# A change to a kernel

A Trainium2 kernel in Tile for eight cores. Each change is traced through the code before it is run; then its result is given, and at the end why.

## The inputs

From the reference program:

~~~python
D_MODEL = 1024
BATCH = 1
SEQ = 1024
DEPTH = 1
CHUNK = 64
Q_BLOCK = 128
PLE_DIM = 256
DEEPNORM_ALPHA = (2 * DEPTH) ** 0.25
DEEPNORM_BETA = (8 * DEPTH) ** -0.25
LN_EPS = 1e-5
RMS_EPS = 1e-6
MIX_WIDTH = D_MODEL
HEAD_DIM = 64
POOL_WIDTH = MIX_WIDTH // 4
POOL_GROUPS = 4
POOL_GROUP_DIM = POOL_WIDTH // POOL_GROUPS
POOL_WINDOWS = (2, 4, 8, 16)
SSD_WIDTH = 3 * MIX_WIDTH // 8
SSD_HEADS = SSD_WIDTH // HEAD_DIM
SSD_GROUPS = 2
SSD_STATE = 128
SSD_CONV = 4
SSD_XBC_WIDTH = SSD_WIDTH + 2 * SSD_GROUPS * SSD_STATE
SB_WIDTH = MIX_WIDTH - POOL_WIDTH - SSD_WIDTH
SB_HEADS = SB_WIDTH // HEAD_DIM
COL_POOL = 0
COL_Z = COL_POOL + POOL_WIDTH
COL_XBC = COL_Z + SSD_WIDTH
COL_DT = COL_XBC + SSD_XBC_WIDTH
COL_Q = COL_DT + SSD_HEADS
COL_K = COL_Q + SB_WIDTH
COL_V = COL_K + SB_WIDTH
IN_COLS = COL_V + SB_WIDTH
D_FF = ((8 * D_MODEL // 3 + 255) // 256) * 256
FFN_CONV = 3
kernel_name = 'hybrid_pool_ssd_stickbreak_deepnorm_trunk'
~~~

The reference program's inputs, by name, type and shape, before any split over the cores:

~~~text
x: bfloat16 [1, 1024, 1024]
p: bfloat16 [1, 1, 1024, 256]
w_in: bfloat16 [1, 1024, 2694]
pool_w: bfloat16 [1, 4, 64, 64]
pool_scale: bfloat16 [1, 256]
ssd_conv_w: bfloat16 [1, 4, 896]
ssd_conv_b: bfloat16 [1, 896]
ssd_dt_bias: bfloat16 [1, 6]
ssd_a_log: bfloat16 [1, 6]
ssd_d: bfloat16 [1, 6]
ssd_norm_w: bfloat16 [1, 384]
w_out: bfloat16 [1, 1024, 1024]
ln1_g: bfloat16 [1, 1024]
ln1_b: bfloat16 [1, 1024]
ffn_w_up: bfloat16 [1, 1024, 5632]
ffn_conv_w: bfloat16 [1, 3, 5632]
ffn_conv_b: bfloat16 [1, 5632]
ffn_w_down: bfloat16 [1, 2816, 1024]
ln2_g: bfloat16 [1, 1024]
ln2_b: bfloat16 [1, 1024]
ple_w_gate: bfloat16 [1, 1024, 1024]
ple_w_proj: bfloat16 [1, 256, 1024]
~~~

## The kernel

This version passes the check below. Parts that the changes do not touch are left out, as marked.

~~~python
from contextlib import ExitStack
import concourse.bass as bass
import concourse.tile as tile
from concourse import mybir
from concourse.libnrt import CoreAddress, get_dma_mask_from_physical, logical_to_physical_core_id
BF = mybir.dt.bfloat16
F32 = mybir.dt.float32
ACT = mybir.ActivationFunctionType
OP = mybir.AluOpType
GROUPS = [list(range(8))]
ALPHA = 2.0 ** 0.25
NEG = -1.0e30
DEP = mybir.DependencyInfo(mybir.DependencyClass.Sync, mybir.DependencyReason.DATA)
_DUMP = ()
def input_shard_spec():
    return {}
def kernel(tc, ins, outs):
    nc = tc.nc
    es = ExitStack()
    ds = bass.ds
    pid_s = nc.sync.partition_id()
    pid_v = nc.vector.partition_id()
    pid_a = nc.scalar.partition_id()
    cst = es.enter_context(tc.sbuf_pool(name="cst", bufs=1))
    wts = es.enter_context(tc.sbuf_pool(name="wts", bufs=1))
    dmp = [0]
    def dump(name, ap, parts=128):
        if name not in _DUMP:
            return
        n = 1
        for d in ap.shape[1:]:
            n *= d
        t = cst.tile([128, 1024], BF, name="dump")
        nc.vector.memset(t[:], 0.0)
        dst = t[0:parts, 0:n]
        names = "abcd"[: len(ap.shape) - 1]
        if len(names) > 1:
            kw = {c: ap.shape[i + 1] for i, c in enumerate(names)}
            dst = dst.rearrange("p (%s) -> p %s" % (" ".join(names), " ".join(names)), **kw)
        nc.vector.tensor_copy(dst, ap)
        nc.sync.dma_start(out=outs[0][0, dmp[0] * 128:(dmp[0] + 1) * 128, :], in_=t[:])
        dmp[0] += 1
    def exchange(out_ap, in_ap, repeat=None, rearrange=None, stream=None):
        with tc.collective(replica_groups=GROUPS, shared_outs=[out_ap], sems=1, stream=stream) as cc:
            inc = cc.remote_dma_broadcast_einops(
                out_ap, in_ap, remote_sem=cc.sems[0], repeat=repeat, rearrange=rearrange)
            cc.wait_inc(cc.sems[0], inc, acquire=[out_ap])
    def after(inst, *earlier):
        for e in earlier:
            tc.add_manual_dep(inst.ins, e.ins.name, DEP, reason="load order")
    pre = []
    def load(out, in_, *gates, depth=3):
        d = nc.sync.dma_start(out=out, in_=in_)
        after(d, *gates)
        if len(pre) >= depth:
            after(d, pre[-depth])
        pre.append(d)
        return d
    x = ins["x"][0]
    win = ins["w_in"][0].rearrange("(k p) c -> p k c", p=128)
    xkv = cst.tile([128, 1024], BF, name="xkv")
    xtok = cst.tile([128, 1024], BF, name="xtok")
    xhal = cst.tile([32, 1024], BF, name="xhal")
    ms = ExitStack()
    ET = mybir.EngineType
    ms.enter_context(tc.manual_schedule(engines={ET.PE, ET.Activation, ET.DVE, ET.Pool, ET.SP}))
    mx = ExitStack()
    mxp = mx.enter_context(tc.sbuf_pool(name="mxp", bufs=1))
    wi = ExitStack()
    wip = wi.enter_context(tc.sbuf_pool(name="wip", bufs=1, side="right"))
    wxa = wip.tile([128, 8, 512], BF, name="wxa")
    wxb = wip.tile([128, 8, 384], BF, name="wxb")
    wdt = wip.tile([128, 8, 6], BF, name="wdt")
    wk = wip.tile([128, 8, 384], BF, name="wk")
    wv = wip.tile([128, 8, 384], BF, name="wv")
    wq = wip.tile([128, 8, 384], BF, name="wq")
    wp = wip.tile([128, 8, 256], BF, name="wp")
    dg = wip.tile([128, 28, 128], BF, name="dg", tag="dgz")
    prmc = cst.tile([28, 128], BF, name="prmc")
    prm = cst.tile([21, 128], BF, name="prm")
    cbr = cst.tile([1, 896], BF, name="cbr")
    hp = cst.tile([128, 3, 6], BF, name="hp")
    pwb = cst.tile([128, 2, 128], BF, name="pwb")
    rows = lambda h: h[:].flatten().rearrange("(t p) -> t p", p=128)
    mhalf = cst.tile([128, 2], F32, name="mhalf")
    nc.vector.memset(mhalf[:], -0.5)
    warm = cst.tile([128, 2], F32, name="warm")
    nc.scalar.activation(warm[:], mhalf[:], ACT.Softplus)
    nc.scalar.dma_start(out=prmc[:], in_=rows(ins["ssd_conv_w"]))
    for i, n in enumerate(("ssd_dt_bias", "ssd_a_log")):
        nc.scalar.dma_start(out=hp[:, i, :], in_=ins[n][0].partition_broadcast(128))
    nc.scalar.dma_start(out=wdt[:], in_=win[:, :, 1536:1542])
    nc.scalar.dma_start(out=cbr[:], in_=ins["ssd_conv_b"][0:1, :])
    nc.sync.dma_start(out=wxa[:, 0:4, :], in_=win[:, 0:4, 640:1152])
    nc.sync.dma_start(out=xtok[0:64, :], in_=x[ds(pid_s * 64, 64), :])
    nc.sync.dma_start(out=xtok[64:128, :], in_=x[ds(pid_s * 64 + 512, 64), :])
    nc.sync.dma_start(out=xhal[0:16, :], in_=x[ds((pid_s * 64 + 1008) % 1024, 16), :])
    nc.sync.dma_start(out=xhal[16:32, :], in_=x[ds(pid_s * 64 + 496, 16), :])
    nc.sync.dma_start(out=wxa[:, 4:8, :], in_=win[:, 4:8, 640:1152])
    nc.sync.dma_start(out=wxb[:], in_=win[:, :, 1152:1536])
    nc.sync.dma_start(out=xkv[:], in_=x[ds(pid_s * 128, 128), :])
# ... lines 102 to 109 left out
    wrm = mxp.tile([128, 512], BF, name="wrm")
    nc.vector.memset(wrm[:], 0.0)
    ident = cst.tile([128, 128], BF, name="ident")
# ... lines 113 to 115 left out
    nones = cst.tile([128, 128], BF, name="nones")
    nc.vector.memset(nones[:], -1.0)
    ones = cst.tile([128, 128], F32, name="ones")
    nc.vector.memset(ones[:], 1.0)
    ahi = 1.1875
    al = cst.tile([128, 2, 128], BF, name="al")
    for i, v in enumerate((ahi, ALPHA - ahi)):
        nc.gpsimd.tensor_scalar(al[:, i, :], ident[:], v, None, OP.mult)
    idh = cst.tile([128, 128], BF, name="idh")
    nc.gpsimd.tensor_scalar(idh[:], ident[:], 0.5, None, OP.mult)
    hrow = cst.tile([1, 128], BF, name="hrow")
    nc.vector.memset(hrow[:], 0.5)
    blk = cst.tile([128, 2], F32, name="blk")
    nc.vector.memset(blk[:], 0.0)
    nc.vector.memset(blk[0:64, 0:1], 1.0)
    nc.vector.memset(blk[64:128, 1:2], 1.0)
    nzt = cst.tile([128, 8], F32, name="nzt")
    nc.vector.memset(nzt[:], 1.0)
    nc.vector.memset(nzt[:, 0:1], 0.0)
    nz = cst.tile([128, 1], F32, name="nz")
    nc.vector.tensor_copy(nz[:], nzt[:, ds(pid_v, 1)])
    iz = cst.tile([128, 1], F32, name="iz")
    nc.vector.tensor_scalar(iz[:], nz[:], -1.0, 1.0, OP.mult, OP.add)
    qz = mxp.tile([128, 3, 2, 128], BF, name="qz")
    nc.vector.memset(qz[0:64, :, 1, :], 0.0)
    nc.vector.memset(qz[64:128, :, 0, :], 0.0)
    hsend = mxp.tile([128, 8, 2, 48], BF, name="hsend")
    nc.vector.memset(hsend[:, 0, 0, :], 0.0)
    acc3 = mxp.tile([128, 768], BF, name="acc3")
    accv = acc3[:].rearrange("p (h c) -> p h c", c=128)
    nc.vector.memset(accv[:, :, 0:64], 0.0)
    m1 = cst.tile([128, 128], F32, name="m1")
# ... lines 148 to 150 left out
    m2 = cst.tile([128, 128], F32, name="m2")
# ... lines 152 to 154 left out
    ngm = cst.tile([128, 128], BF, name="ngm")
# ... lines 156 to 159 left out
    wtab = cst.tile([128, 896], BF, name="wtab")
# ... lines 161 to 163 left out
    ntri = cst.tile([128, 128], BF, name="ntri")
# ... lines 165 to 167 left out
    cnt = cst.tile([128, 2, 64], F32, name="cnt")
# ... lines 169 to 175 left out
    psu = pm.enter_context(tc.psum_pool(name="psu", bufs=2))
    psm = pm.enter_context(tc.psum_pool(name="psm", bufs=3))
    pso = pm.enter_context(tc.psum_pool(name="pso", bufs=1))
    def pt(shape, dt=F32, name="m"):
        return psm.tile(shape, dt, name=name, tag="m")
    def spin(n):
        w = psu.tile([128, 512], F32, name="spin", tag="u")
        for i in range(n):
            nc.tensor.matmul(w[:], lhsT=wrm[:, 0:128], rhs=wrm[:], start=True, stop=True)
# ... lines 185 to 188 left out
    pcc = cst.tile([128, 28], F32, name="pcc")
    nc.vector.tensor_copy(pcc[:], pcv[:])
    dg = wip.tile([128, 28, 128], BF, name="dg", tag="dgz")
# ... lines 192 to 198 left out
    xT = mxp.tile([128, 8, 2, 80], BF, name="xT")
# ... lines 200 to 205 left out
    xTm = mxp.tile([128, 8, 128], BF, name="xTm")
# ... lines 207 to 216 left out
    dtr = mxp.tile([128, 6], F32, name="dtr")
    nc.vector.tensor_add(dtr[:], pdt[:], hp[:, 0, :])
    dt = mxp.tile([128, 6], F32, name="dt")
    nc.scalar.activation(dt[:], dtr[:], ACT.Softplus)
    ea_log = mxp.tile([128, 6], F32, name="ea_log")
# ... lines 222 to 225 left out
    adt = mxp.tile([128, 6], F32, name="adt")
    nc.vector.scalar_tensor_tensor(adt[:], dt[:], -1.0, ea_log[:], OP.mult, OP.mult)
    adt2 = mxp.tile([128, 2, 6], F32, name="adt2")
    for b in range(2):
        nc.vector.tensor_scalar(adt2[:, b, :], adt[:], blk[:, b:b + 1], None, OP.mult)
    adtM = mxp.tile([128, 6, 128], F32, name="adtM", tag="adtM")
    nc.gpsimd.tensor_tensor(adtM[:], m2[:].unsqueeze(1).to_broadcast([128, 6, 128]),
                            adt[:].unsqueeze(2).to_broadcast([128, 6, 128]), OP.mult)
    inv = cst.tile([128, 2, 2, 64], F32, name="inv")
    for t in range(2):
        for hf in range(2):
            w = float((2, 4, 8, 16)[2 * t + hf])
            s = slice(64 * hf, 64 * hf + 64)
            nc.vector.tensor_scalar_min(cnt[s, t, :], cnt[s, t, :], w)
            nc.vector.memset(inv[s, t, :, :], 1.0 / w)
    icnt = cst.tile([128, 2, 64], F32, name="icnt")
# ... lines 242 to 244 left out
    u = mxp.tile([128, 7, 2, 67], BF, name="u")
    for t0, eng in ((0, nc.scalar.copy), (3, nc.vector.tensor_copy), (6, nc.scalar.copy)):
# ... lines 247 to 255 left out
    xkT = mxp.tile([128, 8, 128], BF, name="xkT")
    pxk = [psu.tile([128, 4, 128], BF, name="pxk", tag="u") for i in range(2)]
    for k in range(8):
        nc.tensor.transpose(pxk[k // 4][:, k % 4, :], xkv[:, k * 128:(k + 1) * 128], ident[:])
    nc.vector.tensor_copy(xkT[:, 0:4, :], pxk[0][:])
    nc.scalar.copy(xkT[:, 4:8, :], pxk[1][:])
    pk = pt([128, 3, 128])
    for m in range(3):
        for k in range(8):
            nc.tensor.matmul(pk[:, m, :], lhsT=wk[:, k, m * 128:(m + 1) * 128], rhs=xkT[:, k, :],
                             start=k == 0, stop=k == 7)
    kvs = mxp.tile([128, 768], BF, name="kvs")
    nc.vector.tensor_copy(kvs[:, 0:384].rearrange("p (m q) -> p m q", m=3), pk[:])
    kvE = mxp.tile([128, 8, 768], BF, name="kvE")
    srecv = mxp.tile([128, 8, 108], F32, name="srecv")
    hprev = mxp.tile([128, 8, 2, 48], BF, name="hprev")
    ce = ExitStack()
    cc = ce.enter_context(tc.collective(replica_groups=GROUPS, shared_outs=[kvE[:], srecv[:], hprev[:]], sems=3))
    def send(i, out_ap, in_ap, **kw):
        inc = cc.remote_dma_broadcast_einops(out_ap, in_ap, remote_sem=cc.sems[i], **kw)
        cc.wait_inc(cc.sems[i], inc, acquire=[out_ap])
    th = mxp.tile([128, 7, 128], F32, name="th", tag="th")
    xa = mxp.tile([128, 7, 128], BF, name="xa")
    fl = lambda a: a.rearrange("p t c -> p (t c)")
    for t0, t1 in ((0, 4), (4, 7)):
        pc_ = psu.tile([128, 4, 128], F32, name="pconv", tag="u")
        for t in range(t0, t1):
            for j in range(4):
                nc.tensor.matmul(pc_[:, t - t0, :], lhsT=dg[:, j * 7 + t, :], rhs=u[:, t, :, j:j + 64],
                                 start=j == 0, stop=False)
            nc.tensor.matmul(pc_[:, t - t0, :], lhsT=cbr[0:1, t * 128:(t + 1) * 128], rhs=hrow[:], start=False, stop=True)
        nc.scalar.activation(th[:, t0:t1, :], pc_[:, 0:t1 - t0, :], ACT.Tanh)
        nc.vector.scalar_tensor_tensor(fl(xa[:, t0:t1, :]), fl(th[:, t0:t1, :]), 1.0, fl(pc_[:, 0:t1 - t0, :]),
                                       OP.add, OP.mult)
        if t0 == 0:
            pv = pt([128, 384])
            for k in range(8):
                nc.tensor.matmul(pv[:], lhsT=xkT[:, k, :], rhs=wv[:, k, :], start=k == 0, stop=k == 7)
            kvd = nc.scalar.copy(kvs[:, 384:768], pv[:])
            send(0, kvE[:], kvs[:], repeat="R p f -> S p R f")
    dump("xa", xa[:])
    ptr = pt([128, 5, 128], BF)
    for t in (3, 4, 0, 1, 2):
        nc.tensor.transpose(ptr[:, t, :], xa[:, t, :], ident[:])
    pdd = pt([128, 4, 6])
    nc.tensor.matmul(pdd[:, 0, :], lhsT=m1[:], rhs=adt[:], start=True, stop=True)
    nc.tensor.matmul(pdd[:, 1, :], lhsT=m2[:], rhs=adt[:], start=True, stop=True)
    nc.tensor.matmul(pdd[:, 2:4, :], lhsT=ones[:], rhs=adt2[:], start=True, stop=True)
    dec = mxp.tile([128, 4, 6], F32, name="dec")
    nc.scalar.activation(dec[:], pdd[:], ACT.Exp)
    tot = dec[:, 2:4, :]
    bch = lambda a: a.unsqueeze(2).to_broadcast([128, 6, 64])
    xst = mxp.tile([128, 6, 64], BF, name="xst")
    nc.vector.tensor_copy(xst[:].rearrange("p h c -> p (h c)"), ptr[:, 0:3, :].rearrange("p t c -> p (t c)"))
    btok = mxp.tile([128, 2, 128], BF, name="btok")
    nc.scalar.copy(btok[:], ptr[:, 3:5, :])
    xdt = mxp.tile([128, 6, 64], BF, name="xdt")
    nc.vector.tensor_tensor(xdt[:], xst[:], bch(dt[:]), OP.mult)
    xdd = mxp.tile([128, 6, 64], BF, name="xdd")
    nc.vector.tensor_tensor(xdd[:], xdt[:], bch(dec[:, 0, :]), OP.mult)
    pcb = pt([128, 2, 128])
    for g in range(2):
        nc.tensor.matmul(pcb[:, g, :], lhsT=xa[:, 3 + g, :], rhs=xa[:, 5 + g, :], start=True, stop=True)
    ssend = mxp.tile([128, 8, 108], F32, name="ssend")
    nc.vector.tensor_copy(ssend[:, :, 96:108],
                          tot.rearrange("p b h -> p (b h)").unsqueeze(1).to_broadcast([128, 8, 12]))
    for b in range(2):
        pst = pt([128, 384])
        for g in range(2):
            nc.tensor.matmul(pst[:, g * 192:(g + 1) * 192], lhsT=btok[b * 64:b * 64 + 64, g, :],
                             rhs=xdd[b * 64:b * 64 + 64, 3 * g:3 * g + 3, :].rearrange("p h c -> p (h c)"),
                             start=True, stop=True)
        nc.vector.tensor_copy(
            ssend[:, :, b * 48:b * 48 + 48].rearrange("p s (h c) -> p s h c", h=6),
            pst[:].rearrange("p (h s c) -> p s h c", h=6, s=8))
    send(1, srecv[:], ssend[:], rearrange="R p S f -> S p R f")
    sst = cc.last_trigger
    cbs = mxp.tile([128, 2, 128], BF, name="cbs")
    nc.vector.tensor_copy(cbs[:], pcb[:])
    pq = pt([128, 3, 128])
    for m in range(3):
        for k in range(8):
            nc.tensor.matmul(pq[:, m, :], lhsT=wq[:, k, m * 128:(m + 1) * 128], rhs=xTm[:, k, :],
                             start=k == 0, stop=k == 7)
    nc.scalar.mul(qz[0:64, :, 0, :], pq[0:64, :, :], 0.125)
    nc.vector.tensor_scalar(qz[64:128, :, 1, :], pq[64:128, :, :], 0.125, None, OP.mult)
    wz = wip.tile([128, 8, 384], BF, name="wz", tag="dgz")
    load(wz[:, 0:4, :], win[:, 0:4, 256:640], sst)
    load(wz[:, 4:8, :], win[:, 4:8, 256:640], sst)
    load(wp[:, 0:4, :], win[:, 0:4, 0:256], sst)
    load(wp[:, 4:8, :], win[:, 4:8, 0:256])
    wo = wts.tile([128, 8, 1024], BF, name="wo")
    wosrc = ins["w_out"][0].rearrange("(k p) c -> p k c", p=128)
    for i in range(8):
        load(wo[:, i, :], wosrc[:, i, :])
    wpj = wts.tile([128, 2, 1024], BF, name="wpj")
    for k in range(2):
        load(wpj[:, k, :], ins["ple_w_proj"][0, k * 128:k * 128 + 128, :])
    ptok = cst.tile([128, 256], BF, name="ptok")
    load(ptok[0:64, :], ins["p"][0, 0][ds(pid_s * 64, 64), :])
    load(ptok[64:128, :], ins["p"][0, 0][ds(pid_s * 64 + 512, 64), :])
    wg = wts.tile([128, 8, 1024], BF, name="wg")
# ... lines 358 to 360 left out
    fprm = cst.tile([8, 352], BF, name="fprm")
# ... lines 362 to 367 left out
    wup = wts.tile([128, 8, 2, 352], BF, name="wup")
    upsrc = ins["ffn_w_up"][0].rearrange("(k p) (g c) -> p k g c", p=128, g=2)
    for k in range(0, 8, 2):
        for g in range(2):
            load(wup[:, k:k + 2, g, :], upsrc[:, k:k + 2, g, ds(pid_s * 352, 352)])
    E6 = mxp.tile([128, 6, 128], BF, name="E6")
    G6 = mxp.tile([128, 6, 128], BF, name="G6")
    for g in range(2):
        pde = pt([128, 3, 128])
        nc.tensor.matmul(pde[:], lhsT=m1[:], rhs=adtM[:, 3 * g:3 * g + 3, :], start=True, stop=False)
        nc.tensor.matmul(pde[:], lhsT=ident[:], rhs=ngm[:].unsqueeze(1).to_broadcast([128, 3, 128]),
                         start=False, stop=True)
        nc.scalar.activation(E6[:, 3 * g:3 * g + 3, :], pde[:], ACT.Exp)
    cmask = cst.tile([128, 4, 64], BF, name="cmask")
    for j in range(4):
        nc.vector.tensor_copy(cmask[:, j, :], wtab[:, ds(pid_v * 64 + (384 - 128 * j), 64)])
    for g in range(2):
        nc.vector.tensor_tensor(G6[:, 3 * g:3 * g + 3, :], cbs[:, g, :].unsqueeze(1).to_broadcast([128, 3, 128]),
                                E6[:, 3 * g:3 * g + 3, :], OP.mult)
    xsD = mxp.tile([128, 6, 64], BF, name="xsD")
    nc.vector.tensor_tensor(xsD[:], xst[:], bch(hp[:, 2, :]), OP.mult)
    pprm = pt([128, 21], BF)
    nc.tensor.transpose(pprm[:], prm[:], ident[0:21, 0:21])
    pc = cst.tile([128, 21], F32, name="pc")
    nc.vector.tensor_copy(pc[:], pprm[:])
    units = [(7, 6), (5, 4), (3,), (2,), (1,), (0,)]
    def scores(ps, u):
        if len(u) == 2:
            for s, kb in enumerate(u):
# ... lines 397 to 415 left out
    H = lambda L, s: L[:, s * 384:(s + 1) * 384]
# ... lines 417 to 419 left out
    zt = mxp.tile([128, 384], F32, name="zt")
    zg = mxp.tile([128, 384], F32, name="zg")
    u0 = mxp.tile([128, 2, 2, 80], F32, name="u0")
    gp = nc.gpsimd
    pz = pu = None
    for i, un in enumerate(units):
        ps = psu.tile([128, 768], F32, name="ps", tag="u")
        scores(ps, un)
        kept[i] = ps
        L = mxp.tile([128, 768], BF, name="L%d" % i)
        nc.scalar.activation(L[:], ps[:], ACT.Softplus)
        Ls.append(L)
        if i == 1:
            a5 = mxp.tile([128, 384], BF, name="a5")
            nc.vector.tensor_add(a5[:], H(Ls[0], 0), H(Ls[0], 1))
            a4 = mxp.tile([128, 384], BF, name="a4")
# ... lines 436 to 438 left out
            sdec = mxp.tile([128, 6, 8, 16], F32, name="sdec", tag="th")
            ssta = mxp.tile([128, 6, 8, 16], F32, name="ssta", tag="adtM")
            sout = mxp.tile([128, 6, 8, 16], F32, name="sout")
# ... lines 442 to 450 left out
        if 2 <= i < 5:
            nacc = mxp.tile([128, 768], BF, name="acc%d" % (4 - i))
# ... lines 453 to 476 left out
    po = pso.tile([128, 3, 128], F32, name="po")
    def seg(ps, a, b, lhsT, rhs_of):
        c = a
        while c < b:
            e = min(b, (c // 512 + 1) * 512)
            nc.tensor.matmul(ps[:, c:e], lhsT=lhsT, rhs=rhs_of(c, e), start=False, stop=True, skip_group_check=True)
            c = e
    def weights(i):
# ... lines 485 to 487 left out
        else:
            ps = psu.tile([128, 768], F32, name="ps", tag="u")
# ... lines 490 to 498 left out
        W = wpool.tile([128, 768], BF, name="W")
        nc.scalar.activation(W[:], ps[:], ACT.Exp)
        return W
    def values(i, W, first, last):
        un = units[i]
        for h in range(6):
            o = 64 * (h % 2)
            vl = lambda kb: kvE[:, kb, 384 + h * 64:384 + h * 64 + 64]
            def mm(c0, c1, kb, rhs):
                nc.tensor.matmul(po[o:o + 64, h // 2, c0:c1], lhsT=vl(kb), rhs=rhs,
                                 start=first and h < 2, stop=last, skip_group_check=True)
# ... lines 510 to 514 left out
    mixT = cst.tile([128, 8, 128], BF, name="mixT")
    y1 = mxp.tile([128, 6, 64], F32, name="y1")
    hg = mxp.tile([128, 384], F32, name="hg")
    sq = mxp.tile([128, 384], F32, name="sq")
    ss = mxp.tile([128, 2], F32, name="ss")
    hgn = mxp.tile([128, 384], BF, name="hgn")
    s2 = mxp.tile([128, 2, 2, 80], F32, name="s2")
    s4 = mxp.tile([128, 2, 2, 80], F32, name="s4")
    s8 = mxp.tile([128, 2, 80], F32, name="s8")
    s16 = mxp.tile([128, 2, 80], F32, name="s16")
    pw = mxp.tile([128, 2, 2, 64], F32, name="pw")
    pd = mxp.tile([128, 2, 2, 64], BF, name="pd")
# ... lines 527 to 531 left out
    for t, hf, src in ((0, 0, s2[:, 0]), (0, 1, s4[:, 0]), (1, 0, s8[:]), (1, 1, s16[:])):
# ... lines 533 to 580 left out
    wi.close()
    ltp = es.enter_context(tc.sbuf_pool(name="ltp", bufs=1, side="right", reuse_waits="tile"))
    bc = ltp.tile([128, 2, 1024], BF, name="bc")
    for i, n in enumerate(("ln2_g", "ln2_b")):
        load(bc[:, i, :], ins[n][0].partition_broadcast(128))
    st = cst.tile([128, 2, 6], F32, name="st")
# ... lines 587 to 601 left out
    def ln_scale(st):
        mv = cst.tile([128, 2], F32, name="mv")
        nc.vector.bn_aggr(mv[:], st[:].rearrange("p a b -> p (a b)"))
        rs = cst.tile([128, 1], F32, name="rs")
        nc.vector.tensor_scalar(rs[:], mv[:, 1:2], 1e-5, None, OP.add)
        nc.gpsimd.tensor_tensor(rs[:], rs[:], mhalf[:, 0:1], OP.pow)
        return mv, rs
    pT = cst.tile([128, 2, 128], BF, name="pT")
    pp = pt([128, 2, 128], BF)
    for k in range(2):
        nc.tensor.transpose(pp[:, k, :], ptok[:, k * 128:(k + 1) * 128], ident[:])
    nc.scalar.copy(pT[:], pp[:])
    pj = cst.tile([128, 1024], BF, name="pj")
    ppj = [pt([128, 512]) for n in range(2)]
    for n in range(2):
        for k in range(2):
            nc.tensor.matmul(ppj[n][:], lhsT=pT[:, k, :], rhs=wpj[:, k, n * 512:(n + 1) * 512],
                             start=k == 0, stop=k == 1)
    spin(6)
    mv, rs = ln_scale(st)
    xh = cst.tile([128, 1024], BF, name="xh")
    x1s = cst.tile([128, 8, 128], BF, name="x1s")
    nmr = cst.tile([128, 1], F32, name="nmr")
    nc.vector.tensor_scalar(xh[:, 0:512], pwo[0][:], mv[:, 0:1], rs[:], OP.subtract, OP.mult)
    nc.vector.scalar_tensor_tensor(nmr[:], mv[:, 0:1], -1.0, rs[:], OP.mult, OP.mult)
    nc.scalar.activation(xh[:, 512:1024], pwo[1][:], ACT.Identity, bias=nmr[:], scale=rs[:])
    for n in range(2):
        for hf in range(2):
            pxh = psu.tile([128, 2, 128], BF, name="pxh", tag="u")
# ... lines 631 to 633 left out
            for i, k in enumerate(ks):
                o, src = x1s[:, k, :], pxh[:, i, :]
                if hf:
                    nc.scalar.activation(o, src, ACT.Identity, bias=pc[:, 13 + k:14 + k], scale=pc[:, 5 + k:6 + k])
                else:
                    nc.vector.tensor_scalar(o, src, pc[:, 5 + k:6 + k], pc[:, 13 + k:14 + k], OP.mult, OP.add)
    for n in range(2):
        nc.scalar.copy(pj[:, n * 512:(n + 1) * 512], ppj[n][:])
    dump("x1s", x1s[:])
    ms.close()
    pm.close()
    mx.close()
    fx = es.enter_context(tc.sbuf_pool(name="fx", bufs=1))
    psf = es.enter_context(tc.psum_pool(name="psf", bufs=3))
    psd = es.enter_context(tc.psum_pool(name="psd", bufs=1))
    wdn = [ltp.tile([128, 8, 1024], BF, name="wdn%d" % t) for t in range(2)]
    dsrc = ins["ffn_w_down"][0].rearrange("(r q) c -> r q c", r=8)
    def load_dn(tl, t, *gate):
        n = 128 if t < 2 else 96
        for r in range(0, 8, 2):
            load(tl[0:n, r:r + 2, :], dsrc[r:r + 2, t * 128:t * 128 + n, :].rearrange("r q c -> q r c"),
                 *gate)
    wdn.append(fx.tile([128, 8, 1024], BF, name="wdn2"))
    p1 = psf.tile([128, 3, 8], BF, name="p1", tag="f")
# ... lines 658 to 660 left out
    fc = cst.tile([128, 3, 8], F32, name="fc")
    nc.vector.tensor_copy(fc[:, 0:2, :], p1[:, 0:2, :])
    nc.vector.tensor_copy(fc[0:96, 2, :], p1[0:96, 2, :])
    x1E = fx.tile([128, 2, 8, 4, 128], BF, name="x1E", tag="big")
# ... lines 665 to 668 left out
    x1T = lambda k: x1s[:, k, :]
    sg = fx.tile([128, 1024], F32, name="sg")
    pgt = psf.tile([128, 1024], F32, name="pf", tag="f")
    for n in range(2):
        for k in range(8):
            nc.tensor.matmul(pgt[:, n * 512:(n + 1) * 512], lhsT=x1T(k), rhs=wg[:, k, n * 512:(n + 1) * 512],
                             start=k == 0, stop=k == 7)
    pdn = psd.tile([128, 1024], F32, name="pdn")
    for k in range(8):
        for i in range(2):
            nc.tensor.matmul(pdn[:, k * 128:(k + 1) * 128], lhsT=x1T(k), rhs=al[:, i, :],
                             start=k % 4 == 0 and i == 0, stop=False, skip_group_check=True)
    nc.scalar.activation(sg[:], pgt[:], ACT.Tanh, scale=0.5)
    ple = fx.tile([128, 1024], BF, name="ple")
    nc.vector.scalar_tensor_tensor(ple[:], sg[:], 1.0, pj[:], OP.add, OP.mult)
    cbuf = es.enter_context(tc.sbuf_pool(name="cbuf", bufs=2))
    ffr = []
    for t in range(3):
        n = 128 if t < 2 else 96
        cs = []
        for g in range(2):
            pf = psf.tile([128, 1024], F32, name="pf", tag="f")
# ... lines 691 to 697 left out
            c = cbuf.tile([128, 1024], F32, name="c%d" % g)
# ... lines 699 to 705 left out
        sl = cbuf.tile([128, 1024], F32, name="sl")
        nc.scalar.activation(sl[0:n, :], cs[0][0:n, :], ACT.Silu)
        asd = fx.tile([128, 8, 2, 64], BF, name="asd%d" % t)
# ... lines 709 to 711 left out
        fr = fx.tile([128, 8, 128], BF, name="ffr%d" % t)
        exchange(fr[0:n], asd[0:n].rearrange("p s b c -> p s (b c)"), rearrange="R p S f -> S p R f",
                 stream="a%d" % t)
        ffr.append(fr)
    for n in range(2):
        nc.tensor.matmul(pdn[:, n * 512:(n + 1) * 512], lhsT=idh[:], rhs=ple[:, n * 512:(n + 1) * 512],
                         start=False, stop=False, skip_group_check=True)
    for t in range(3):
        n = 128 if t < 2 else 96
        for hf in range(2):
            for r in range(8):
                nc.tensor.matmul(pdn[:, hf * 512:(hf + 1) * 512], lhsT=ffr[t][0:n, r, :],
                                 rhs=wdn[t][0:n, r, hf * 512:(hf + 1) * 512],
                                 start=False, stop=t == 2 and r == 7, skip_group_check=True)
    st2 = cst.tile([128, 2, 6], F32, name="st2")
    for n in range(2):
        nc.vector.bn_stats(st2[:, n, :], pdn[:, n * 512:(n + 1) * 512])
    mv, rs = ln_scale(st2)
    fin = [fx.tile([128, 512], BF, name="fin%d" % n) for n in range(2)]
    xo = [fx.tile([128, 512], BF, name="xo%d" % n) for n in range(2)]
    nc.vector.tensor_scalar(xo[0][:], pdn[:, 0:512], mv[:, 0:1], rs[:], OP.subtract, OP.mult)
    for n in range(2):
        s = slice(n * 512, (n + 1) * 512)
        if n:
            nc.vector.tensor_scalar(xo[1][:], pdn[:, s], mv[:, 0:1], rs[:], OP.subtract, OP.mult)
        nc.vector.tensor_mul(fin[n][:], xo[n][:], bc[:, 0, s])
        nc.vector.tensor_add(fin[n][:], fin[n][:], bc[:, 1, s])
    finE = [fx.tile([128, 8, 512], BF, name="finE%d" % n) for n in range(2)]
    def store(n, r, src):
        for b in range(2):
            dst = outs[0][0, b * 512:(b + 1) * 512, n * 512:(n + 1) * 512].rearrange("(r i) c -> i r c", r=8)
            nc.sync.dma_start(out=dst[:, r, :], in_=src[b * 64:b * 64 + 64])
    masks = {}
    with tc.collective(replica_groups=GROUPS, shared_outs=[f[:] for f in finE], sems=2, stream="out") as cc:
        for arm in tc.SwitchCoreId([mybir.EngineType.Pool, mybir.EngineType.SP], n=128):
# ... lines 747 to 749 left out
            to = CoreAddress.from_physical(root)
            mask = lambda c: get_dma_mask_from_physical(logical_to_physical_core_id(c, arm.node_id_4), root)
            if rank:
                for n in range(2):
                    cc.remote_dma(finE[n][:, rank, :], fin[n][:], remote_sem=cc.sems[n], pid=to.pnc,
                                  routing_id=to.rid, dma_engine_mask=mask(arm.logical))
            else:
                cc.wait_entry_barrier(synchronizes=[f[:] for f in finE])
                total = sum(bin(mask(base + r)).count("1") for r in range(1, 8))
                for n in range(2):
                    cc.wait_inc(cc.sems[n], total, acquire=[finE[n][:]])
                for n in range(2):
                    store(n, 0, fin[n][:])
                    store(n, slice(1, 8), finE[n][:, 1:8, :])
    es.close()
~~~

## The check

Each version is built for the chip and then run in the instruction-level simulator with its race detector on. The run must end, and the outputs must be finite and agree with the reference within bounds. A version can fail by a data race, a semaphore race, a deadlock, NaN or inf, wrong values, a read of memory that it has not written, or a refusal by the build. The simulator fills memory that was never written with NaN and refuses most reads of bytes that still belong to an earlier tile. Tile gives a tile its slot at its first write; tiles of one tag take their slots in the order in which the code first writes them, while other ready work may be reordered; a deadlock over slots is found when the kernel is built. The race detector takes semaphore waits and drains, with what follows from them, as order. Queue order serves between TensorE's matmuls and transposes, except in the row-tile case below; on another engine it does not order a compute instruction's write after an earlier compute instruction's read, whatever the distance. It also counts as data races, when nothing orders them, two engines on one PSUM bank and 32-partition quadrant, reads included; two matmuls from different row tiles of one tiling mode into one bank and quadrant; and two Pool instructions in which different Q7 cores both read or both write the same 16 partitions, the cores being counted from each operand's start partition. A wait on an engine's compute instruction covers its earlier compute instructions. Most reads of SBUF or PSUM bytes last written under another tensor's name are refused, padding included.

## Change 1, to the kernel above

~~~diff
--- before.py
+++ after.py
@@ -78,7 +78,8 @@
     dg = wip.tile([128, 28, 128], BF, name="dg", tag="dgz")
     prmc = cst.tile([28, 128], BF, name="prmc")
     prm = cst.tile([21, 128], BF, name="prm")
-    cbr = cst.tile([1, 896], BF, name="cbr")
+    cbr = mxp.tile([128, 896], BF, name="cbr")
+    nc.vector.memset(cbr[:], 0.0)
     hp = cst.tile([128, 3, 6], BF, name="hp")
     pwb = cst.tile([128, 2, 128], BF, name="pwb")
     rows = lambda h: h[:].flatten().rearrange("(t p) -> t p", p=128)
@@ -90,7 +91,7 @@
     for i, n in enumerate(("ssd_dt_bias", "ssd_a_log")):
         nc.scalar.dma_start(out=hp[:, i, :], in_=ins[n][0].partition_broadcast(128))
     nc.scalar.dma_start(out=wdt[:], in_=win[:, :, 1536:1542])
-    nc.scalar.dma_start(out=cbr[:], in_=ins["ssd_conv_b"][0:1, :])
+    nc.scalar.dma_start(out=cbr[0:1, :], in_=ins["ssd_conv_b"][0:1, :])
     nc.sync.dma_start(out=wxa[:, 0:4, :], in_=win[:, 0:4, 640:1152])
     nc.sync.dma_start(out=xtok[0:64, :], in_=x[ds(pid_s * 64, 64), :])
     nc.sync.dma_start(out=xtok[64:128, :], in_=x[ds(pid_s * 64 + 512, 64), :])
@@ -123,7 +124,7 @@
         nc.gpsimd.tensor_scalar(al[:, i, :], ident[:], v, None, OP.mult)
     idh = cst.tile([128, 128], BF, name="idh")
     nc.gpsimd.tensor_scalar(idh[:], ident[:], 0.5, None, OP.mult)
-    hrow = cst.tile([1, 128], BF, name="hrow")
+    hrow = cst.tile([128, 128], BF, name="hrow")
     nc.vector.memset(hrow[:], 0.5)
     blk = cst.tile([128, 2], F32, name="blk")
     nc.vector.memset(blk[:], 0.0)
@@ -231,6 +232,9 @@
     adtM = mxp.tile([128, 6, 128], F32, name="adtM", tag="adtM")
     nc.gpsimd.tensor_tensor(adtM[:], m2[:].unsqueeze(1).to_broadcast([128, 6, 128]),
                             adt[:].unsqueeze(2).to_broadcast([128, 6, 128]), OP.mult)
+    cmask = cst.tile([128, 4, 64], BF, name="cmask")
+    for j in range(4):
+        nc.vector.tensor_copy(cmask[:, j, :], wtab[:, ds(pid_v * 64 + (384 - 128 * j), 64)])
     inv = cst.tile([128, 2, 2, 64], F32, name="inv")
     for t in range(2):
         for hf in range(2):
@@ -259,13 +263,6 @@
         nc.tensor.transpose(pxk[k // 4][:, k % 4, :], xkv[:, k * 128:(k + 1) * 128], ident[:])
     nc.vector.tensor_copy(xkT[:, 0:4, :], pxk[0][:])
     nc.scalar.copy(xkT[:, 4:8, :], pxk[1][:])
-    pk = pt([128, 3, 128])
-    for m in range(3):
-        for k in range(8):
-            nc.tensor.matmul(pk[:, m, :], lhsT=wk[:, k, m * 128:(m + 1) * 128], rhs=xkT[:, k, :],
-                             start=k == 0, stop=k == 7)
-    kvs = mxp.tile([128, 768], BF, name="kvs")
-    nc.vector.tensor_copy(kvs[:, 0:384].rearrange("p (m q) -> p m q", m=3), pk[:])
     kvE = mxp.tile([128, 8, 768], BF, name="kvE")
     srecv = mxp.tile([128, 8, 108], F32, name="srecv")
     hprev = mxp.tile([128, 8, 2, 48], BF, name="hprev")
@@ -274,29 +271,6 @@
     def send(i, out_ap, in_ap, **kw):
         inc = cc.remote_dma_broadcast_einops(out_ap, in_ap, remote_sem=cc.sems[i], **kw)
         cc.wait_inc(cc.sems[i], inc, acquire=[out_ap])
-    th = mxp.tile([128, 7, 128], F32, name="th", tag="th")
-    xa = mxp.tile([128, 7, 128], BF, name="xa")
-    fl = lambda a: a.rearrange("p t c -> p (t c)")
-    for t0, t1 in ((0, 4), (4, 7)):
-        pc_ = psu.tile([128, 4, 128], F32, name="pconv", tag="u")
-        for t in range(t0, t1):
-            for j in range(4):
-                nc.tensor.matmul(pc_[:, t - t0, :], lhsT=dg[:, j * 7 + t, :], rhs=u[:, t, :, j:j + 64],
-                                 start=j == 0, stop=False)
-            nc.tensor.matmul(pc_[:, t - t0, :], lhsT=cbr[0:1, t * 128:(t + 1) * 128], rhs=hrow[:], start=False, stop=True)
-        nc.scalar.activation(th[:, t0:t1, :], pc_[:, 0:t1 - t0, :], ACT.Tanh)
-        nc.vector.scalar_tensor_tensor(fl(xa[:, t0:t1, :]), fl(th[:, t0:t1, :]), 1.0, fl(pc_[:, 0:t1 - t0, :]),
-                                       OP.add, OP.mult)
-        if t0 == 0:
-            pv = pt([128, 384])
-            for k in range(8):
-                nc.tensor.matmul(pv[:], lhsT=xkT[:, k, :], rhs=wv[:, k, :], start=k == 0, stop=k == 7)
-            kvd = nc.scalar.copy(kvs[:, 384:768], pv[:])
-            send(0, kvE[:], kvs[:], repeat="R p f -> S p R f")
-    dump("xa", xa[:])
-    ptr = pt([128, 5, 128], BF)
-    for t in (3, 4, 0, 1, 2):
-        nc.tensor.transpose(ptr[:, t, :], xa[:, t, :], ident[:])
     pdd = pt([128, 4, 6])
     nc.tensor.matmul(pdd[:, 0, :], lhsT=m1[:], rhs=adt[:], start=True, stop=True)
     nc.tensor.matmul(pdd[:, 1, :], lhsT=m2[:], rhs=adt[:], start=True, stop=True)
@@ -304,8 +278,59 @@
     dec = mxp.tile([128, 4, 6], F32, name="dec")
     nc.scalar.activation(dec[:], pdd[:], ACT.Exp)
     tot = dec[:, 2:4, :]
+    E6 = mxp.tile([128, 6, 128], BF, name="E6")
+    G6 = mxp.tile([128, 6, 128], BF, name="G6")
+    def block_decays(g):
+        pde = pt([128, 3, 128])
+        nc.tensor.matmul(pde[:], lhsT=m1[:], rhs=adtM[:, 3 * g:3 * g + 3, :], start=True, stop=False)
+        nc.tensor.matmul(pde[:], lhsT=ident[:], rhs=ngm[:].unsqueeze(1).to_broadcast([128, 3, 128]),
+                         start=False, stop=True)
+        nc.scalar.activation(E6[:, 3 * g:3 * g + 3, :], pde[:], ACT.Exp)
+    block_decays(0)
+    kvs = mxp.tile([128, 768], BF, name="kvs")
+    pk = pt([128, 3, 128])
+    for m in range(3):
+        for k in range(8):
+            nc.tensor.matmul(pk[:, m, :], lhsT=wk[:, k, m * 128:(m + 1) * 128], rhs=xkT[:, k, :],
+                             start=k == 0, stop=k == 7)
+    nc.vector.tensor_copy(kvs[:, 0:384].rearrange("p (m q) -> p m q", m=3), pk[:])
+    pv = pt([128, 384])
+    for k in range(8):
+        nc.tensor.matmul(pv[:], lhsT=xkT[:, k, :], rhs=wv[:, k, :], start=k == 0, stop=k == 7)
+    nc.scalar.copy(kvs[:, 384:768], pv[:])
+    send(0, kvE[:], kvs[:], repeat="R p f -> S p R f")
+    kst = cc.last_trigger
+    th = mxp.tile([128, 7, 128], F32, name="th", tag="th")
+    xa = mxp.tile([128, 7, 128], BF, name="xa")
+    fl = lambda a: a.rearrange("p t c -> p (t c)")
+    pcs = []
+    for t0, t1 in ((0, 4), (4, 7)):
+        pc_ = psu.tile([128, 4, 128], F32, name="pconv", tag="u")
+        for t in range(t0, t1):
+            for j in range(4):
+                nc.tensor.matmul(pc_[:, t - t0, :], lhsT=dg[:, j * 7 + t, :], rhs=u[:, t, :, j:j + 64],
+                                 start=j == 0, stop=False)
+            nc.tensor.matmul(pc_[:, t - t0, :], lhsT=cbr[:, t * 128:(t + 1) * 128], rhs=hrow[:], start=False, stop=True)
+        nc.scalar.activation(th[:, t0:t1, :], pc_[:, 0:t1 - t0, :], ACT.Tanh)
+        nc.vector.scalar_tensor_tensor(fl(xa[:, t0:t1, :]), fl(th[:, t0:t1, :]), 1.0, fl(pc_[:, 0:t1 - t0, :]),
+                                       OP.add, OP.mult)
+    dump("xa", xa[:])
+    pq = pt([128, 3, 128])
+    for m in range(3):
+        for k in range(8):
+            nc.tensor.matmul(pq[:, m, :], lhsT=wq[:, k, m * 128:(m + 1) * 128], rhs=xTm[:, k, :],
+                             start=k == 0, stop=k == 7)
+    ptr = pt([128, 5, 128], BF)
+    for t in (0, 1, 2, 3, 4):
+        nc.tensor.transpose(ptr[:, t, :], xa[:, t, :], ident[:])
+    pcb = pt([128, 2, 128])
+    for g in range(2):
+        nc.tensor.matmul(pcb[:, g, :], lhsT=xa[:, 3 + g, :], rhs=xa[:, 5 + g, :], start=True, stop=True)
+    block_decays(1)
+    nc.scalar.mul(qz[0:64, :, 0, :], pq[0:64, :, :], 0.125)
     bch = lambda a: a.unsqueeze(2).to_broadcast([128, 6, 64])
     xst = mxp.tile([128, 6, 64], BF, name="xst")
+    nc.vector.tensor_scalar(qz[64:128, :, 1, :], pq[64:128, :, :], 0.125, None, OP.mult)
     nc.vector.tensor_copy(xst[:].rearrange("p h c -> p (h c)"), ptr[:, 0:3, :].rearrange("p t c -> p (t c)"))
     btok = mxp.tile([128, 2, 128], BF, name="btok")
     nc.scalar.copy(btok[:], ptr[:, 3:5, :])
@@ -313,41 +338,36 @@
     nc.vector.tensor_tensor(xdt[:], xst[:], bch(dt[:]), OP.mult)
     xdd = mxp.tile([128, 6, 64], BF, name="xdd")
     nc.vector.tensor_tensor(xdd[:], xdt[:], bch(dec[:, 0, :]), OP.mult)
-    pcb = pt([128, 2, 128])
-    for g in range(2):
-        nc.tensor.matmul(pcb[:, g, :], lhsT=xa[:, 3 + g, :], rhs=xa[:, 5 + g, :], start=True, stop=True)
     ssend = mxp.tile([128, 8, 108], F32, name="ssend")
-    nc.vector.tensor_copy(ssend[:, :, 96:108],
+    nc.gpsimd.tensor_copy(ssend[:, :, 96:108],
                           tot.rearrange("p b h -> p (b h)").unsqueeze(1).to_broadcast([128, 8, 12]))
-    for b in range(2):
-        pst = pt([128, 384])
+    xsD = mxp.tile([128, 6, 64], BF, name="xsD")
+    def block_states():
+        for b in range(2):
+            pst = pt([128, 384])
+            for g in range(2):
+                nc.tensor.matmul(pst[:, g * 192:(g + 1) * 192], lhsT=btok[b * 64:b * 64 + 64, g, :],
+                                 rhs=xdd[b * 64:b * 64 + 64, 3 * g:3 * g + 3, :].rearrange("p h c -> p (h c)"),
+                                 start=True, stop=True)
+            nc.vector.tensor_copy(
+                ssend[:, :, b * 48:b * 48 + 48].rearrange("p s (h c) -> p s h c", h=6),
+                pst[:].rearrange("p (h s c) -> p s h c", h=6, s=8))
+        send(1, srecv[:], ssend[:], rearrange="R p S f -> S p R f")
         for g in range(2):
-            nc.tensor.matmul(pst[:, g * 192:(g + 1) * 192], lhsT=btok[b * 64:b * 64 + 64, g, :],
-                             rhs=xdd[b * 64:b * 64 + 64, 3 * g:3 * g + 3, :].rearrange("p h c -> p (h c)"),
-                             start=True, stop=True)
-        nc.vector.tensor_copy(
-            ssend[:, :, b * 48:b * 48 + 48].rearrange("p s (h c) -> p s h c", h=6),
-            pst[:].rearrange("p (h s c) -> p s h c", h=6, s=8))
-    send(1, srecv[:], ssend[:], rearrange="R p S f -> S p R f")
-    sst = cc.last_trigger
-    cbs = mxp.tile([128, 2, 128], BF, name="cbs")
-    nc.vector.tensor_copy(cbs[:], pcb[:])
-    pq = pt([128, 3, 128])
-    for m in range(3):
-        for k in range(8):
-            nc.tensor.matmul(pq[:, m, :], lhsT=wq[:, k, m * 128:(m + 1) * 128], rhs=xTm[:, k, :],
-                             start=k == 0, stop=k == 7)
-    nc.scalar.mul(qz[0:64, :, 0, :], pq[0:64, :, :], 0.125)
-    nc.vector.tensor_scalar(qz[64:128, :, 1, :], pq[64:128, :, :], 0.125, None, OP.mult)
+            nc.vector.tensor_tensor(G6[:, 3 * g:3 * g + 3, :], pcb[:, g, :].unsqueeze(1).to_broadcast([128, 3, 128]),
+                                    E6[:, 3 * g:3 * g + 3, :], OP.mult)
+        return cc.last_trigger
+    sst = block_states()
+    nc.gpsimd.tensor_tensor(xsD[:], xst[:], bch(hp[:, 2, :]), OP.mult)
     wz = wip.tile([128, 8, 384], BF, name="wz", tag="dgz")
-    load(wz[:, 0:4, :], win[:, 0:4, 256:640], sst)
-    load(wz[:, 4:8, :], win[:, 4:8, 256:640], sst)
-    load(wp[:, 0:4, :], win[:, 0:4, 0:256], sst)
+    load(wz[:, 0:4, :], win[:, 0:4, 256:640], kst)
+    load(wz[:, 4:8, :], win[:, 4:8, 256:640], kst)
+    load(wp[:, 0:4, :], win[:, 0:4, 0:256], kst)
     load(wp[:, 4:8, :], win[:, 4:8, 0:256])
     wo = wts.tile([128, 8, 1024], BF, name="wo")
     wosrc = ins["w_out"][0].rearrange("(k p) c -> p k c", p=128)
     for i in range(8):
-        load(wo[:, i, :], wosrc[:, i, :])
+        load(wo[:, i, :], wosrc[:, i, :], *((sst,) if i < 3 else ()))
     wpj = wts.tile([128, 2, 1024], BF, name="wpj")
     for k in range(2):
         load(wpj[:, k, :], ins["ple_w_proj"][0, k * 128:k * 128 + 128, :])
@@ -370,22 +390,6 @@
     for k in range(0, 8, 2):
         for g in range(2):
             load(wup[:, k:k + 2, g, :], upsrc[:, k:k + 2, g, ds(pid_s * 352, 352)])
-    E6 = mxp.tile([128, 6, 128], BF, name="E6")
-    G6 = mxp.tile([128, 6, 128], BF, name="G6")
-    for g in range(2):
-        pde = pt([128, 3, 128])
-        nc.tensor.matmul(pde[:], lhsT=m1[:], rhs=adtM[:, 3 * g:3 * g + 3, :], start=True, stop=False)
-        nc.tensor.matmul(pde[:], lhsT=ident[:], rhs=ngm[:].unsqueeze(1).to_broadcast([128, 3, 128]),
-                         start=False, stop=True)
-        nc.scalar.activation(E6[:, 3 * g:3 * g + 3, :], pde[:], ACT.Exp)
-    cmask = cst.tile([128, 4, 64], BF, name="cmask")
-    for j in range(4):
-        nc.vector.tensor_copy(cmask[:, j, :], wtab[:, ds(pid_v * 64 + (384 - 128 * j), 64)])
-    for g in range(2):
-        nc.vector.tensor_tensor(G6[:, 3 * g:3 * g + 3, :], cbs[:, g, :].unsqueeze(1).to_broadcast([128, 3, 128]),
-                                E6[:, 3 * g:3 * g + 3, :], OP.mult)
-    xsD = mxp.tile([128, 6, 64], BF, name="xsD")
-    nc.vector.tensor_tensor(xsD[:], xst[:], bch(hp[:, 2, :]), OP.mult)
     pprm = pt([128, 21], BF)
     nc.tensor.transpose(pprm[:], prm[:], ident[0:21, 0:21])
     pc = cst.tile([128, 21], F32, name="pc")
@@ -611,13 +615,7 @@
     for k in range(2):
         nc.tensor.transpose(pp[:, k, :], ptok[:, k * 128:(k + 1) * 128], ident[:])
     nc.scalar.copy(pT[:], pp[:])
-    pj = cst.tile([128, 1024], BF, name="pj")
-    ppj = [pt([128, 512]) for n in range(2)]
-    for n in range(2):
-        for k in range(2):
-            nc.tensor.matmul(ppj[n][:], lhsT=pT[:, k, :], rhs=wpj[:, k, n * 512:(n + 1) * 512],
-                             start=k == 0, stop=k == 1)
-    spin(6)
+    spin(9)
     mv, rs = ln_scale(st)
     xh = cst.tile([128, 1024], BF, name="xh")
     x1s = cst.tile([128, 8, 128], BF, name="x1s")
@@ -637,12 +635,19 @@
                     nc.scalar.activation(o, src, ACT.Identity, bias=pc[:, 13 + k:14 + k], scale=pc[:, 5 + k:6 + k])
                 else:
                     nc.vector.tensor_scalar(o, src, pc[:, 5 + k:6 + k], pc[:, 13 + k:14 + k], OP.mult, OP.add)
+    pj = cst.tile([128, 1024], BF, name="pj")
+    ppj = [pt([128, 512]) for n in range(2)]
     for n in range(2):
+        for k in range(2):
+            nc.tensor.matmul(ppj[n][:], lhsT=pT[:, k, :], rhs=wpj[:, k, n * 512:(n + 1) * 512],
+                             start=k == 0, stop=k == 1)
         nc.scalar.copy(pj[:, n * 512:(n + 1) * 512], ppj[n][:])
     dump("x1s", x1s[:])
     ms.close()
     pm.close()
     mx.close()
+    ms = ExitStack()
+    ms.enter_context(tc.manual_schedule(engines={ET.PE, ET.Activation, ET.DVE, ET.Pool}))
     fx = es.enter_context(tc.sbuf_pool(name="fx", bufs=1))
     psf = es.enter_context(tc.psum_pool(name="psf", bufs=3))
     psd = es.enter_context(tc.psum_pool(name="psd", bufs=1))
@@ -673,10 +678,10 @@
         for k in range(8):
             nc.tensor.matmul(pgt[:, n * 512:(n + 1) * 512], lhsT=x1T(k), rhs=wg[:, k, n * 512:(n + 1) * 512],
                              start=k == 0, stop=k == 7)
-    pdn = psd.tile([128, 1024], F32, name="pdn")
+    pdn = [psd.tile([128, 512], F32, name="pdn%d" % n) for n in range(2)]
     for k in range(8):
         for i in range(2):
-            nc.tensor.matmul(pdn[:, k * 128:(k + 1) * 128], lhsT=x1T(k), rhs=al[:, i, :],
+            nc.tensor.matmul(pdn[k // 4][:, (k % 4) * 128:(k % 4 + 1) * 128], lhsT=x1T(k), rhs=al[:, i, :],
                              start=k % 4 == 0 and i == 0, stop=False, skip_group_check=True)
     nc.scalar.activation(sg[:], pgt[:], ACT.Tanh, scale=0.5)
     ple = fx.tile([128, 1024], BF, name="ple")
@@ -714,35 +719,39 @@
                  stream="a%d" % t)
         ffr.append(fr)
     for n in range(2):
-        nc.tensor.matmul(pdn[:, n * 512:(n + 1) * 512], lhsT=idh[:], rhs=ple[:, n * 512:(n + 1) * 512],
+        nc.tensor.matmul(pdn[n][:], lhsT=idh[:], rhs=ple[:, n * 512:(n + 1) * 512],
                          start=False, stop=False, skip_group_check=True)
     for t in range(3):
         n = 128 if t < 2 else 96
         for hf in range(2):
             for r in range(8):
-                nc.tensor.matmul(pdn[:, hf * 512:(hf + 1) * 512], lhsT=ffr[t][0:n, r, :],
+                nc.tensor.matmul(pdn[hf][:], lhsT=ffr[t][0:n, r, :],
                                  rhs=wdn[t][0:n, r, hf * 512:(hf + 1) * 512],
                                  start=False, stop=t == 2 and r == 7, skip_group_check=True)
     st2 = cst.tile([128, 2, 6], F32, name="st2")
     for n in range(2):
-        nc.vector.bn_stats(st2[:, n, :], pdn[:, n * 512:(n + 1) * 512])
+        nc.vector.bn_stats(st2[:, n, :], pdn[n][:])
     mv, rs = ln_scale(st2)
-    fin = [fx.tile([128, 512], BF, name="fin%d" % n) for n in range(2)]
-    xo = [fx.tile([128, 512], BF, name="xo%d" % n) for n in range(2)]
-    nc.vector.tensor_scalar(xo[0][:], pdn[:, 0:512], mv[:, 0:1], rs[:], OP.subtract, OP.mult)
-    for n in range(2):
-        s = slice(n * 512, (n + 1) * 512)
-        if n:
-            nc.vector.tensor_scalar(xo[1][:], pdn[:, s], mv[:, 0:1], rs[:], OP.subtract, OP.mult)
-        nc.vector.tensor_mul(fin[n][:], xo[n][:], bc[:, 0, s])
-        nc.vector.tensor_add(fin[n][:], fin[n][:], bc[:, 1, s])
-    finE = [fx.tile([128, 8, 512], BF, name="finE%d" % n) for n in range(2)]
+    nmr = cst.tile([128, 1], F32, name="nmr2")
+    cuts = ((0, 256), (256, 512), (512, 1024))
+    fin = [fx.tile([128, b - a], BF, name="fin%d" % n) for n, (a, b) in enumerate(cuts)]
+    xo = [fx.tile([128, b - a], BF, name="xo%d" % n) for n, (a, b) in enumerate(cuts)]
+    for n, (a, b) in enumerate(cuts):
+        if n < 2:
+            nc.vector.tensor_scalar(xo[n][:], pdn[0][:, a:b], mv[:, 0:1], rs[:], OP.subtract, OP.mult)
+        else:
+            nc.scalar.activation(xo[n][:], pdn[1][:], ACT.Identity, bias=nmr[:], scale=rs[:])
+        nc.vector.tensor_mul(fin[n][:], xo[n][:], bc[:, 0, a:b])
+        nc.vector.tensor_add(fin[n][:], fin[n][:], bc[:, 1, a:b])
+        if n == 0:
+            nc.vector.scalar_tensor_tensor(nmr[:], mv[:, 0:1], -1.0, rs[:], OP.mult, OP.mult)
+    finE = [fx.tile([128, 8, b - a], BF, name="finE%d" % n) for n, (a, b) in enumerate(cuts)]
     def store(n, r, src):
         for b in range(2):
-            dst = outs[0][0, b * 512:(b + 1) * 512, n * 512:(n + 1) * 512].rearrange("(r i) c -> i r c", r=8)
+            dst = outs[0][0, b * 512:(b + 1) * 512, cuts[n][0]:cuts[n][1]].rearrange("(r i) c -> i r c", r=8)
             nc.sync.dma_start(out=dst[:, r, :], in_=src[b * 64:b * 64 + 64])
-    masks = {}
-    with tc.collective(replica_groups=GROUPS, shared_outs=[f[:] for f in finE], sems=2, stream="out") as cc:
+    ms.close()
+    with tc.collective(replica_groups=GROUPS, shared_outs=[f[:] for f in finE], sems=3, stream="out") as cc:
         for arm in tc.SwitchCoreId([mybir.EngineType.Pool, mybir.EngineType.SP], n=128):
             rank = arm.logical % 8
             base = arm.logical - rank
@@ -750,15 +759,19 @@
             to = CoreAddress.from_physical(root)
             mask = lambda c: get_dma_mask_from_physical(logical_to_physical_core_id(c, arm.node_id_4), root)
             if rank:
-                for n in range(2):
+                for n in range(3):
                     cc.remote_dma(finE[n][:, rank, :], fin[n][:], remote_sem=cc.sems[n], pid=to.pnc,
                                   routing_id=to.rid, dma_engine_mask=mask(arm.logical))
             else:
                 cc.wait_entry_barrier(synchronizes=[f[:] for f in finE])
                 total = sum(bin(mask(base + r)).count("1") for r in range(1, 8))
-                for n in range(2):
+                for n in range(3):
                     cc.wait_inc(cc.sems[n], total, acquire=[finE[n][:]])
-                for n in range(2):
-                    store(n, 0, fin[n][:])
-                    store(n, slice(1, 8), finE[n][:, 1:8, :])
+                with tc.manual_schedule(engines={ET.SP}):
+                    store(0, 0, fin[0][:])
+                    store(1, 0, fin[1][:])
+                    store(0, slice(1, 8), finE[0][:, 1:8, :])
+                    store(2, 0, fin[2][:])
+                    store(1, slice(1, 8), finE[1][:, 1:8, :])
+                    store(2, slice(1, 8), finE[2][:, 1:8, :])
     es.close()
~~~

### Trace

**1. The diff, hunk by hunk.**
- `cbr`: from `cst` [1,896] to `mxp` [128,896] BF, with a DVE memset. The ACT-queue DMA now fills row 0.
- `hrow`: [1,128] to [128,128].
- `cmask`: four DVE copies from `wtab`, moved earlier.
- `pk`, `kvs`, the conv loop and `ptr`: removed from the old place. `pdd`/`dec` now come first.
- `E6`, `G6`, `block_decays(0)`: moved earlier, PSUM tag "m".
- `pk`, `pv`, send 0, `kst`, conv, `pq`, `ptr`, `pcb`, `block_decays(1)`: new order, tag "m" (3 slots) and tag "u".
- The `qz` writes follow. The tail of `ssend` and `xsD` go to Pool. `block_states` has two `pst` tiles, send 1, and `G6` read straight from `pcb`. `cbs` is gone.
- Load gates: `kst` for `wz`/`wp`, `sst` for `wo` 0..2.
- `ppj`/`pj` after the `x1s` work; `spin(9)`.
- A second `manual_schedule` without SP. `pdn` is split into two one-bank tiles.
- The tail is cut in three: `fin`, `xo`, `finE`, 3 semaphores, SP stores in manual order.

**2. `cbr` and `hrow`.** The matmul is now `lhsT=cbr[:, t*128:(t+1)*128], rhs=hrow[:]` with K=128. Are rows 1..127 written? `nc.vector.memset(cbr[:], 0.0)` writes all of them, and the DMA on row 0 is a tracked write after it. The sum is 0.5·bias plus 127 products 0·0.5, the same value. `hrow` is memset whole. The storage per partition does not grow, since a one-row tile already reserves its bytes on every partition.

**3. `cmask`.** It reads `wtab`, whose writers are left out but stand at lines 161 to 163, above the new place. For core 0 and j=3 the start is 0. For core 7 and j=0 it is 448+384=832, ending at 896, the width. It stays in bounds.

**4. Size of tag "m".** `pt` always uses `tag="m"` in `psm`, `bufs=3`. `psu` holds two [128,768] F32 tiles of 3072 bytes, two banks each, so 4 banks. `psm` has 3 and `pso` 1. All 8 banks are taken, and "m" has exactly three slots. Call them A, B, C.

**5. First writes of "m", by hand, on PE in code order.**
- `pdd` takes A; its reader is ACT Exp into `dec`.
- `pde` (g=0) takes B; its reader is ACT Exp into `E6[:, 0:3]`.
- `pk` takes C; its reader is the DVE copy to `kvs`.
- `pv` needs A. The `dec` Exp stands earlier on ACT and depends only on `pdd`, so A frees. The reader of `pv` is ACT copy to `kvs[:, 384:768]`.
- `pq` needs B. The E6 Exp for g=0 is earlier on ACT, so B frees. Its readers are `nc.scalar.mul(qz[0:64, :, 0, :], pq[0:64...])` and the DVE `tensor_scalar` into `qz[64:128]`.
- `ptr` needs C. The DVE copy of `pk` is earlier, so C frees. Its readers are `xst` (DVE) and `btok` (ACT).
- `pcb` needs A. The ACT copy of `pv` is earlier, so A frees. Its readers are the two `G6` multiplies inside `block_states`.
- `pde` (g=1), in `block_decays(1)`, needs a fourth slot. A is `pcb`, B is `pq`, C is `ptr`.

**6. Can any of the three be released before `pde` (g=1) is written?** The lines in order are:
`block_decays(1)`
`nc.scalar.mul(qz[0:64, :, 0, :], pq[0:64, :, :], 0.125)`
then the DVE `tensor_scalar` on `pq`, `nc.vector.tensor_copy(xst...)`, `nc.scalar.copy(btok[:], ptr[:, 3:5, :])`.
`block_decays(1)` ends with `nc.scalar.activation(E6[:, 3:6, :], pde[:], ACT.Exp)`, placed on ACT ahead of the `mul`.
- B (`pq`) needs the ACT `mul`, behind that Exp.
- C (`ptr`) needs the ACT `btok` copy, also behind it.
- A (`pcb`) needs the `G6` multiplies, and these follow `pst` matmuls on PE that are behind `pde`.

**7. Could ACT run the `mul` first?** The region is inside `ms.enter_context(tc.manual_schedule(engines={ET.PE, ET.Activation, ET.DVE, ET.Pool, ET.SP}))`, closed only at `ms.close()` much later. ACT and PE are both named, so their code order is kept. The Trainium skill's PSUM page also states that the ScalarE queue is strict FIFO, so the chip does not pass the Exp either. The cycle is: PE matmul into `pde` waits for the release of `pq`; that release waits for ACT `mul`; `mul` stands behind ACT Exp of `pde`; the Exp waits for the matmul.

**8. Did the old order have this?** It had `ptr`, `pdd`, `pcb`, then `pst` 0: `xst` and `btok` had been issued with nothing pending ahead of them that needed `pst`. `pq` followed the `cbs` copy, and both `pde` tiles came after the `qz` writes. No fourth live tile occurred, so the count of three agrees with the earlier code.

**9. Tag "u" in the conv.** `pxk` takes both slots and is read by DVE and ACT before. `pconv` twice reuses them; the Tanh and the DVE op follow each. It closes.

**10. Operands.** Pool `tensor_copy` reads `tot`, a view of `dec` in SBUF; `xsD` on Pool reads `xst` and `hp`, both SBUF. `G6` takes one PSUM input, `pcb`, with `E6` in SBUF. All are legal.

**11. Gates.** `kst` is the send 0 trigger and `sst` the send 1 trigger; both precede the gated loads in code. `wz` shares "dgz" with `dg`, whose last readers are the conv matmuls, earlier on PE.

**12. Tail.** `psf` 3×2 banks plus `pdn0`, `pdn1` is 8 banks. `start` at k=0 and k=4, i=0 opens each bank once. `fin` totals 256+256+512 columns, as before. `nmr2` is written at n=0 and read by ACT at n=2. `wait_inc` runs on three semaphores, one for each `finE`. `ppj` is now created after the `xh` reads and the `x1s` writes, which shortens its life.

**13. Forecast.** Steps 5 to 7 give a slot cycle on tag "m" that is certain under the fixed engine order, and the build looks for it. No other fault was found. The remaining doubt is whether `manual_schedule` binds ACT's order as strictly as its name and its engine set say. A deadlock is expected.

Verdict before the run: it deadlocks (chance of passing: 7 in 100).

### Result

The version deadlocked.

~~~text
concourse.bass_interp.DeadlockException: Deadlock detected!
Tile m_554 (needed by I-555, InstMatmult from kernel.py::285) is waiting for a slot of tag 'm' (without tag= or offset=, a tile's tag is its name) of pool 'psm' (bufs=3); all of that tag's slots are held by m_520, m_545, m_551.
If the tiles on a line above must be live at the same time, raise bufs= for their tag or give some of them another tag.
Core 0, ins I-556, InstMatmult from kernel.py::286 deadlocked waiting for instruction I-555, InstMatmult from kernel.py::285 to start in instruction I-556
Core 0, ins I-557, InstActivation from kernel.py::288 deadlocked waiting for instruction I-556, InstMatmult from kernel.py::286 to complete in instruction I-557
Core 0, ins I-558, InstActivation from kernel.py::330 deadlocked waiting for instruction I-557, InstActivation from kernel.py::288 to start in instruction I-558
Core 0, ins I-560, InstTensorScalarPtr from kernel.py::333 deadlocked waiting for instruction I-558, InstActivation from kernel.py::330 to complete in instruction I-560
Core 0, ins I-561, InstTensorCopy from kernel.py::334 deadlocked waiting for instruction I-560, InstTensorScalarPtr from kernel.py::333 to start in instruction I-561
Core 0, ins I-563, InstTensorCopy from kernel.py::336 deadlocked waiting for instruction I-561, InstTensorCopy from kernel.py::334 to complete in instruction I-563
Core 0, ins I-563, InstTensorCopy from kernel.py::336 deadlocked waiting for instruction I-558, InstActivation from kernel.py::330 to start in instruction I-563
Core 0, ins I-565, InstTensorTensor from kernel.py::338 deadlocked waiting for instruction I-561, InstTensorCopy from kernel.py::334 to complete in instruction I-565
Core 0, ins I-567, InstTensorTensor from kernel.py::340 deadlocked waiting for instruction I-565, InstTensorTensor from kernel.py::338 to complete in instruction I-567
Core 0, ins I-572, InstMatmult from kernel.py::349 deadlocked waiting for instr
~~~

## Trying a fix

Steps 5 to 7 found it. `m_554` is `pde` of `block_decays(1)`, needed by I-555; `m_520`, `m_545` and `m_551` are `pq`, `ptr` and `pcb`. The `mul` I-558 stands behind the Exp I-557. Both reads of `pq` must precede the call.

~~~diff
--- before.py
+++ after.py
@@ -327,9 +327,9 @@
     for g in range(2):
         nc.tensor.matmul(pcb[:, g, :], lhsT=xa[:, 3 + g, :], rhs=xa[:, 5 + g, :], start=True, stop=True)
-    block_decays(1)
     nc.scalar.mul(qz[0:64, :, 0, :], pq[0:64, :, :], 0.125)
     bch = lambda a: a.unsqueeze(2).to_broadcast([128, 6, 64])
     xst = mxp.tile([128, 6, 64], BF, name="xst")
     nc.vector.tensor_scalar(qz[64:128, :, 1, :], pq[64:128, :, :], 0.125, None, OP.mult)
+    block_decays(1)
     nc.vector.tensor_copy(xst[:].rearrange("p h c -> p (h c)"), ptr[:, 0:3, :].rearrange("p t c -> p (t c)"))
     btok = mxp.tile([128, 2, 128], BF, name="btok")
~~~

Both reads of `pq` now precede the Exp on their queues, so `pde` takes its slot. The two `pst` tiles then use the slots of `ptr` and `pde`, whose readers need no later matmul, while `pcb` stays until `G6`. Three slots suffice and no buffer grows. The risk is a fault hidden behind the deadlock: the second `manual_schedule`, the SP schedule inside the arm, or left-out lines in the feed-forward part. Chance of passing: 83 in 100.

The patched version passed the check.

The run confirms that three slots of tag `m` serve the new order, and no further fault showed; the patched version was not run on a chip. The patch cures the fault and gives up only the Exp's place ahead of the `qz` writes. "Both reads of `pq` must precede the call" is too strict. By the printed order the DVE read waits for the ACT `mul` and for nothing that needs `pde`, so moving the `mul` alone ahead of the call would break the cycle. Moving the two reads of `ptr` ahead of the call, in place of those of `pq`, would also free a slot. Neither was run. No hunk was tested alone.

## Why change 1 failed

The deciding rule comes from the code and the message: `manual_schedule` names `ET.PE` and `ET.Activation`, so code order is kept, and a slot frees only after its tile's last reader. In the kernel before the change, both `pde` tiles followed the `qz` writes, so the readers of `pq` and `ptr` stood ahead of them.

On a chip. The build stops while the instructions are being ordered, so no program exists and nothing reaches a chip.

The trace in hindsight. Steps 5 to 7 decided it, and they hold. Recounted: 4+3+1 PSUM banks, 832+64=896 for `cmask`, and 3×2+2 banks in the tail all hold. The result settles the doubt in step 13: `manual_schedule` does hold ACT's order. Step 5 assumed that the left-out earlier `m` tiles were already released, and step 3 relied on unprinted `wtab` writers; neither affects the cycle. The patched version keeps the conv, Pool and tail changes and passes, which agrees with steps 9 to 12 finding no second fault.

To carry over. When a change reorders tiles of one tag, or their readers, under `manual_schedule`, count the live tiles of the tag at each first write. If every slot is held, check at least that some holder has no reader that waits, through its engine's code order or through data, for an instruction that needs the new tile. Readers that all stand ahead of that first write in code order meet this, but a later reader on an engine that is not held up can meet it too.
